# A change to a kernel

A Trainium2 kernel in raw Bass. Each change is traced through the code before it is run; then its result is given, and at the end why.

## The inputs

From the reference program:

~~~python
D_MODEL = 1024
BATCH = 1
SEQ = 256
DEPTH = 1
HEAD_DIM = 64
N_DIFF_HEADS = D_MODEL // HEAD_DIM // 2
DIFF_QK_DIM = HEAD_DIM // 2
N_DIL_HEADS = D_MODEL // HEAD_DIM // 2
N_HEADS_TOTAL = N_DIFF_HEADS + N_DIL_HEADS
MIX_WIDTH = N_HEADS_TOTAL * HEAD_DIM
DIL_PATTERNS = ((128, 1), (512, 4), (2048, 16))
Q_BLOCK = 128
N_EXPERTS = 32
TOP_K = 4
D_FF = D_MODEL
SWIGLU_LIMIT = 7.0
SWIGLU_ALPHA = 1.702
MOE_BLOCK = 256
NORM_EPS = 1e-5
DIFF_Q_COLS = N_DIFF_HEADS * 2 * DIFF_QK_DIM
DIFF_K_COLS = N_DIFF_HEADS * 2 * DIFF_QK_DIM
DIFF_V_COLS = N_DIFF_HEADS * HEAD_DIM
DIL_Q_COLS = N_DIL_HEADS * HEAD_DIM
DIL_K_COLS = N_DIL_HEADS * HEAD_DIM
DIL_V_COLS = N_DIL_HEADS * HEAD_DIM
IN_COLS = DIFF_Q_COLS + DIFF_K_COLS + DIFF_V_COLS + DIL_Q_COLS + DIL_K_COLS + DIL_V_COLS
kernel_name = "hybrid_diffattn_dilated_moe_block"
_drawn_inputs = setup_inputs
def setup_inputs(seed: int = 0) -> dict:
    key = jax.random.key(seed)
    ks = jax.random.split(key, 18)
    f32 = jnp.float32
    nrm = lambda k, shape, scale: jax.random.normal(k, shape, f32) * scale
    return {
        "x": nrm(ks[0], (BATCH, SEQ, D_MODEL), 1.0),
        "attn_norm_w": 1.0 + nrm(ks[1], (DEPTH, D_MODEL), 0.02),
        "w_in": nrm(ks[2], (DEPTH, D_MODEL, IN_COLS), D_MODEL ** -0.5),
        "diff_lambda_q1": nrm(ks[3], (DEPTH, DIFF_QK_DIM), 0.1),
        "diff_lambda_k1": nrm(ks[4], (DEPTH, DIFF_QK_DIM), 0.1),
        "diff_lambda_q2": nrm(ks[5], (DEPTH, DIFF_QK_DIM), 0.1),
        "diff_lambda_k2": nrm(ks[6], (DEPTH, DIFF_QK_DIM), 0.1),
        "diff_subln_w": 1.0 + nrm(ks[7], (DEPTH, HEAD_DIM), 0.02),
        "w_out": nrm(ks[8], (DEPTH, MIX_WIDTH, D_MODEL), MIX_WIDTH ** -0.5),
        "ffn_norm_w": 1.0 + nrm(ks[9], (DEPTH, D_MODEL), 0.02),
        "router_w": nrm(ks[10], (DEPTH, D_MODEL, N_EXPERTS), D_MODEL ** -0.5),
        "router_b": nrm(ks[11], (DEPTH, N_EXPERTS), 0.01),
        "w_gate_up": nrm(ks[12], (DEPTH, N_EXPERTS, D_MODEL, 2 * D_FF), D_MODEL ** -0.5),
        "b_gate_up": nrm(ks[13], (DEPTH, N_EXPERTS, 2 * D_FF), 0.01),
        "w_down": nrm(ks[14], (DEPTH, N_EXPERTS, D_FF, D_MODEL), D_FF ** -0.5),
        "b_down": nrm(ks[15], (DEPTH, N_EXPERTS, D_MODEL), 0.01),
        "final_norm_w": 1.0 + nrm(ks[16], (D_MODEL,), 0.02),
    }
def setup_inputs(seed=0):
    import zlib
    import numpy as np
    out = dict(_drawn_inputs(seed))
    spreads = {}
    factors = {'b_gate_up': 8.0, 'b_down': 8.0, 'final_norm_w': 2.858}
    for name, (base, spread) in spreads.items():
        noise = np.random.default_rng([zlib.crc32(name.encode()), seed]).standard_normal(out[name].shape)
        drawn = base * np.exp(spread * noise) if base else spread * noise
        out[name] = __import__('jax').numpy.asarray(drawn.astype(out[name].dtype))
    for name, factor in factors.items():
        out[name] = (out[name] * factor).astype(out[name].dtype)
    return out
~~~

## The kernel

This version passes the check below. Parts that the changes do not touch are left out, as marked.

~~~python
import numpy as np
import concourse.bass as bass
from concourse import mybir
from concourse.alu_op_type import AluOpType as ALU
from contextlib import ExitStack
F32 = mybir.dt.float32
I32 = mybir.dt.int32
U32 = mybir.dt.uint32
BF16 = mybir.dt.bfloat16
ACT = mybir.ActivationFunctionType
AX = mybir.AxisListType
P = 128
T, D = 256, 1024
TT = T // P
KT = D // P
HD = 64
NH = 8
# ... lines 18 to 20 left out
NE, TOPK, FF = 32, 4, 1024
# ... lines 22 to 27 left out
WS = 2048
GUN, DNN = 8, 2
# ... lines 30 to 32 left out
def moe_block(nc, x, attn_norm_w, w_in, lq1, lk1, lq2, lk2, subln_w, w_out, ffn_norm_w, router_w, router_b,
              w_gate_up, b_gate_up, w_down, b_down, final_norm_w, out):
    ctx = ExitStack()
    with ctx:
        def sb(name, shape, dt=F32):
            return ctx.enter_context(nc.sbuf_tensor(name, shape, dt))
        def sem(name):
            return ctx.enter_context(nc.semaphore(name))
        gu_ring = sb("gu_ring", [P, 2 * GUN, WS])
        dn_ring = sb("dn_ring", [P, 2 * DNN, WS])
        xres = sb("xres", [P, TT, D])
# ... lines 44 to 53 left out
        prm = sb("prm", [P, 17])
        rb = sb("rb", [P, NE])
        ffn_p = sb("ffn_p", [P, KT])
        ffn_4 = prm[:, 0:KT]
        st = sb("st", [P, 64])
        more_rounds = sb("more_rounds", [P, 1], I32)
        hT = gu_ring[:, 12, :].rearrange("p (k t) -> p k t", k=KT)
        qkT = gu_ring[:, 13:15, :].rearrange("p s (m t) -> p (s m) t", t=T)
        vS = gu_ring[:, 15, :].rearrange("p (a c) -> p a c", a=TT)
        NB = 2 * FF + D
        dn_flat = dn_ring[:, :, :].rearrange("p s c -> p (s c)")
        bias_rows, bias_rest = dn_flat[:, 0:NB], dn_flat[:, 2 * WS:2 * WS + NB]
# ... lines 66 to 74 left out
        mult = part(5504, 384)
# ... lines 76 to 80 left out
        tri = part(5120, P // 2).bitcast(BF16)
        ones = part(5120 + P // 2, P // 2).bitcast(BF16)
# ... lines 83 to 86 left out
        sel_k = part(2048, 128).bitcast(BF16).rearrange("p (a k e) -> p a k e", a=TT, k=TOPK)
        selg_k = part(2304, 256).rearrange("p (a k e) -> p a k e", a=TT, k=TOPK)
# ... lines 89 to 91 left out
        logitsT = part(3072, T)
# ... lines 93 to 98 left out
        xg = part(3584, 1024).rearrange("p (k n) -> p k n", k=KT)
# ... lines 100 to 107 left out
        psum = ctx.enter_context(nc.psum_tensor("psum", [P, 8, 512], F32))
        bank = [psum[:, i, :] for i in range(8)]
        x_in = [sem(f"x_in{i}") for i in range(TT)]
        prm_in = sem("prm_in")
        small_in = sem("small_in")
# ... lines 113 to 119 stand in the diff
        gu_wide = [sem(f"gu_wide{i}") for i in range(4)]
        dn_wide = [sem(f"dn_wide{i}") for i in range(2)]
        x1_copied = sem("x1_copied")
        x1_turned = sem("x1_turned")
# ... lines 124 to 144 left out
        hT_done = sem("hT_done")
        hT_ready_v = sem("hT_ready_v")
        hT_ready_a = sem("hT_ready_a")
# ... lines 148 to 183 left out
        top_ready = sem("top_ready")
        top_exp = sem("top_exp")
        chosen_ready = sem("chosen_ready")
        pos_done = sem("pos_done")
# ... lines 188 to 193 stand in the diff
        gu_used = sem("gu_used")
        dn_used = sem("dn_used")
        sig_ready = sem("sig_ready")
        act_ready = sem("act_ready")
# ... lines 198 to 208 left out
        TURN_AT = {4: 0, 6: 1, 8: 2, 10: 3}
# ... lines 210 to 213 left out
        FILLED = (0, 0, 8, 14, 20, 26, 32, 36, 42, 48)
        OUT = {9: [(0, 1), (0, 0)], 10: [(1, 0)], 11: [(1, 1)], 12: [(2, 0)], 13: [(2, 1)], 14: [(3, 0)], 15: [(3, 1)]}
        LOGITS, LOGITS_TURNED = ((0, 0), (4, 2 * P)), ((1, 0), (5, 2 * P))
        block = ctx.enter_context(nc.Block())
# ... lines 218 to 230 stand in the diff
                        rows = bias_rows[NE * q:NE * (q + 1), :]
                        sp.dma_start(rows[:, 0:2 * FF], b_gate_up[0, :, :]).then_inc(bias_in, 16)
                        sp.dma_start(rows[:, 2 * FF:NB], b_down[0, :, :]).then_inc(bias_in, 16)
                    for i, v in enumerate((lq1, lk1, lq2, lk2)):
                        sp.dma_start(lam_rows[:, i, :], v.broadcast_to([P, DK])).then_inc(small_in, 16)
                    sp.dma_start(rb[:, :], router_b.broadcast_to([P, NE])).then_inc(small_in, 16)
                for q in range(g == 0, 4):
                    s = 4 * g + q
                    sp.dma_start(gu_ring[:, s, :].rearrange("p (k c) -> p k c", k=2),
                                 w_in_v[:, 2 * q:2 * q + 2, D * g:D * (g + 1)]).then_inc(w_in_in[s], 16)
            w_out_v = w_out.rearrange("o (k p) c -> p (o k) c", p=P)
            gu_v = w_gate_up[0, :, :, :].rearrange("e (q p j) c -> p e q (j c)", p=P, j=2)
# ... lines 243 to 245 left out
            def load_gu(e, half, q):
                s = 4 * half + q
                w = gu_v[:, e, q, :] if e < 4 else gu_v4[:, e, q // 2, 2 * WS * (q % 2):2 * WS * (q % 2 + 1)]
                sp.dma_start(gu_ring[:, 2 * s:2 * s + 2, :].rearrange("p j c -> p (j c)"), w).then_inc(gu_in[s], 16)
            def load_wide(e, half, q):
                r = GUN * half + 4 * q
                sp.dma_start(gu_ring[:, r:r + 4, :].rearrange("p (e j) c -> p e (j c)", e=1),
# ... lines 253 to 257 left out
            for s in range(GUN):
# ... lines 259 to 266 left out
                elif s == 6:
# ... lines 268 to 272 left out
            sp.dma_start(dn_odd[:, 2, :], dn_v[:, 1, 1, 0:WS]).then_inc(dn_in[3], 16)
            sp.wait_ge(scores_done, 2 * NH)
            sp.dma_start(gu_ring[:, 14, :], gu_v[:, 1, 3, 0:WS]).then_inc(gu_in[7], 16)
# ... lines 276 to 279 left out
            sp.dma_start(gu_ring[:, 15, :], gu_v[:, 1, 3, WS:2 * WS]).then_inc(gu_in[7], 16)
            sp.wait_ge(w_out_used, 9)
            sp.dma_start(dn_ring[:, 2, :], dn_v[:, 0, 1, 0:WS]).then_inc(dn_in[1], 16)
            sp.wait_ge(x1_done, 2 * TT)
            sp.dma_start(dn_ring[:, 3, :], dn_v[:, 0, 1, WS:2 * WS]).then_inc(dn_in[1], 16)
            sp.dma_start(dn_odd[:, 3, :], dn_v[:, 1, 1, WS:2 * WS]).then_inc(dn_in[3], 16)
            def gu(e, chunks=range(4)):
                for q in chunks:
                    sp.wait_ge(gu_used, GUN * (e // 2 - 1) + (4 * (e % 2) + q + 1) + EXTRA)
                    load_gu(e, e % 2, q)
            def dn(e):
                for q in range(DNN):
                    sp.wait_ge(dn_used, 2 * (e - 2) + q + 1)
                    load_dn(e, e % 2, q)
# ... lines 294 to 300 stand in the diff
            sp.wait_ge(rounds_ready, 1)
            more = sp.value_load(more_rounds[0:1, 0:1], min_val=0, max_val=ROUNDS - 1)
            gu(3)
            dn(2)
# ... lines 305 to 309 left out
            def load_gu_half(j, e, half):
                for q in range(2):
                    sp.wait_ge(gu_used, j * GUN + (4 * half + 2 * q + 2 - GUN + EXTRA))
# ... lines 313 to 327 left out
            def load_gu_late(j, e, half, chunks=range(4)):
                for q in chunks:
                    sp.wait_ge(gu_used, j * GUN + (4 * half + q + 1 - GUN + EXTRA))
# ... lines 331 to 340 left out
            sp.wait_ge(gu_used, j * GUN - 1 + EXTRA)
            sp.dma_start(gu_ring[:, 12, :], last4[:, 0, :]).then_inc(gu_tail[0], 16)
            sp.dma_start(gu_ring[:, 13, :], last4[:, 1, :]).then_inc(gu_tail[1], 16)
            sp.wait_ge(gu_used, j * GUN + EXTRA)
            sp.dma_start(gu_ring[:, 14, :], last4[:, 2, :]).then_inc(gu_tail[2], 16)
            sp.dma_start(gu_ring[:, 15, 0:FF], last4[:, 3, 0:FF]).then_inc(gu_tail[3], 16)
            sp.dma_start(gu_ring[:, 15, FF:WS], last4[:, 3, FF:WS]).then_inc(gu_tail[4], 16)
            sp.wait_ge(dn_used, j * (2 * DNN))
            sp.dma_start(dn_odd[:, 0, :], dn_v[:, NE - 1, 0, 0:WS]).then_inc(dn_tail[0], 16)
            sp.dma_start(dn_odd[:, 1, :], dn_v[:, NE - 1, 0, WS:2 * WS]).then_inc(dn_tail[1], 16)
            sp.dma_start(dn_odd[:, 2, :], dn_v[:, NE - 1, 1, 0:WS]).then_inc(dn_tail[2], 16)
            sp.dma_start(dn_odd[:, 3, 0:D], dn_v[:, NE - 1, 1, WS:WS + D]).then_inc(dn_tail[3], 16)
            sp.dma_start(dn_odd[:, 3, D:WS], dn_v[:, NE - 1, 1, WS + D:2 * WS]).then_inc(dn_tail[4], 16)
            sp.wait_ge(gu_used, j * GUN + EXTRA + 1)
            sp.dma_start(gu_ring[:, 0, 0:D], final_norm_w.rearrange("(a d) -> a d", a=1).broadcast_to([P, D]))\
# ... lines 356 to 362 left out
        def _(pool):
# ... lines 364 to 374 left out
            for dst in (dist_diff, dist_int):
                nc.gpsimd.iota(dst[:, T:T + P], pattern=[[-1, P]], base=0, channel_multiplier=1,
                               allow_small_or_imprecise_dtypes=True).then_inc(tables, 1)
                nc.gpsimd.iota(dst[:, 0:T], pattern=[[-1, T]], base=P, channel_multiplier=1,
# ... lines 379 to 381 left out
            def rsqrt(n, src, dst):
                pool.wait_ge(ms_ready, n)
                nc.gpsimd.tensor_tensor(dst, src, st[:, 62:63].broadcast_to(list(dst.shape)), ALU.pow)\
# ... lines 385 to 387 left out
            def norm_probs(g):
                pool.wait_ge(sums_ready, g - NH + 1)
                z = 40 + 2 * (g % 2)
                for c, w, a in ((0, T, 1), (T, P, 0)):
                    pr = probs[g % 2][:, c:c + w]
                    last = nc.gpsimd.tensor_scalar(pr, pr, st[:, z + a:z + a + 1], None, ALU.mult)
# ... lines 394 to 402 left out
            link(nc.gpsimd.memset(ones, 1.0))
            nc.gpsimd.affine_select(out=tri, in_=ones, compare_op=ALU.is_gt, fill=0.0, base=0,
# ... lines 405 to 410 left out
        def _(act):
            act.dma_start(prm_rows[0:8, :], attn_norm_w.rearrange("o (k p) -> (o k) p", p=P)).then_inc(prm_in, 16)
            act.dma_start(prm_rows[8:16, :], ffn_norm_w.rearrange("o (k p) -> (o k) p", p=P)).then_inc(prm_in, 16)
            def squares(a):
                return nc.scalar.activation(hmix[:, a, :], xres[:, a, :], ACT.Square, accum_out=st[:, a:a + 1])
            def x1_squares(a):
                b = (6, 2)[a]
                return nc.scalar.activation(psum[:, b:b + 2, :], xres[:, a, :].rearrange("p (c n) -> p c n", c=2), ACT.Square,
                                            accum_out=st[:, a:a + 1])
# ... lines 420 to 435 stand in the diff
                act.dma_start(prm[HD * i:HD * (i + 1), 16:17], subln_w.rearrange("o d -> d o")).then_inc(sub_in, 16)
            def keep_v(done, n, b0, c0):
                act.wait_ge(done, n)
                act.wait_ge(rs_ready, 1)
                for a in range(TT):
                    last = nc.scalar.activation(vS[:, a, c0:c0 + 512], bank[b0 + a][:, :], ACT.Copy,
                                                scale=st[:, 2 + a:3 + a])
                last.then_inc(v_ready, 1)
            def exps(g):
# ... lines 445 to 448 left out
                for c, w, i in ((0, T, 2), (T, P, 0)):
                    for m in range(maps):
                        acc = {"accum_out": st[:, z + i + m:z + i + m + 1]} if g < NH else {}
                        last = nc.scalar.activation(s[:, m, c:c + w], s[:, m, c:c + w], ACT.Exp,
                                                    bias=st[:, lo + i + m:lo + i + m + 1], scale=-1.0, **acc)
                last.then_inc(exp_done, 1)
            def turn_probs(g):
# ... lines 456 to 458 left out
                elif g >= 1:
                    act.wait_ge(pv_done, min(g, NH))
                nc.scalar.activation(probsT[g % 2 if g >= NH else 0], bank[6][:, 0:384], ACT.Copy).then_inc(probsT_ready, 1)
            def keep_pv(g):
                act.wait_ge(pv_done, g + 1)
                nc.scalar.activation(hmix[:, :, HD * g:HD * (g + 1)],
                                     bank[7][:, 0:P].rearrange("p (a d) -> p a d", a=TT), ACT.Copy).then_inc(pv_read, 1)
            def keep_mixT(kt):
# ... lines 467 to 469 left out
                scale = prm[:, 16:17] if kt < NH // 2 else 1.0
                nc.scalar.activation(mixT[:, kt, :], bank[7][:, P:P + T], ACT.Copy, scale=scale)\
                    .then_inc(mixT_ready, 1)
            exps(0)
            for g in range(2 * NH + 1):
# ... lines 475 to 488 left out
                if g == NH:
                    act.wait_ge(scores_read, NH)
                    act.dma_start(rw, router_w.rearrange("o (k p) e -> p (o k) e", p=P)).then_inc(rw_in, 16)
                    act.dma_start(ffn_p[:, :].rearrange("p (q j) -> p q j", j=2),
                                  ffn_norm_w.rearrange("o (q p j) -> p (o q) j", p=P, j=2)).then_inc(ffn_in, 16)
            keep_mixT(NH - 1)
            for a in range(TT):
                if a == 1:
                    act.wait_ge(x1T_done, KT + 4)
                    nc.scalar.activation(x1T[1][:, 0:4, :].rearrange("p k t -> p (k t)"), bank[6][:, :], ACT.Copy)\
# ... lines 499 to 511 left out
            nc.scalar.activation(st[:, 61:62], st[:, 61:62], ACT.Sigmoid, scale=ALPHA).then_inc(sig_top, 1)
            def keep_actT(n):
                act.wait_ge(actT_done, n)
                nc.scalar.activation(actT, bank[7][:, :], ACT.Copy).then_inc(actT_ready, 1)
            def keep_y(n):
                act.wait_ge(dn_used, n)
                nc.scalar.activation(yrow, bank[4][:, :], ACT.Copy).then_inc(yrow_ready, 1)
            def keep_comb(n, b=7):
                act.wait_ge(selT_done, n)
                nc.scalar.activation(combT, bank[b][:, 0:T], ACT.Copy).then_inc(combT_ready, 1)
            def expert(j, half, last=False):
# ... lines 523 to 526 left out
                else:
                    act.wait_ge(gu_used, nth(4, 4) + EXTRA)
                nc.scalar.activation(sig_t, bank[2][:, :], ACT.Sigmoid, scale=ALPHA).then_inc(sig_ready, 1)
# ... lines 530 to 536 left out
            act.wait_ge(gu_used, 4 + EXTRA)
            nc.scalar.activation(sig_t, bank[2][:, :], ACT.Sigmoid, scale=ALPHA).then_inc(sig_ready, 1)
# ... lines 539 to 541 left out
            act.wait_ge(gu_used, 8 + EXTRA)
            nc.scalar.activation(yrow, bank[5][:, :], ACT.Sigmoid, scale=ALPHA).then_inc(sig_ready, 1)
# ... lines 544 to 550 left out
            for i in range(2 * TT):
                if i:
                    act.wait_ge(x1_turned, i)
                nc.scalar.activation(bank[7][:, :], xres[:, i // 2, 512 * (i % 2):512 * (i % 2 + 1)], ACT.Copy)\
# ... lines 555 to 566 left out
            for a in range(TT):
                act.wait_ge(h_ready, 2 * a + 2)
                act.dma_start(out_v[:, a, 512:D], hmix[:, a, 512:D]).then_inc(out_done, 16)
        @block.tensor
        def _(pe):
            mm = nc.tensor.matmul
            def turn(dst, src, rows=P):
                return nc.tensor.transpose(dst, src, ident[0:rows, 0:rows])
            pe.wait_ge(filler_made, 1)
# ... lines 576 to 597 stand in the diff
                    if k % 2:
                        last.then_inc(dqk_used, 1)
                else:
                    for a in range(TT):
                        last = mm(bank[6 + a][:, :], hT[:, k, P * a:P * (a + 1)], w[:, 0:512], start=(k == 0),
# ... lines 603 to 605 left out
            def project_half(chunk, h, k):
                g = (1, 2, 2)[chunk]
                w = gu_ring[:, 4 * g + k // 2, D * (k % 2):D * (k % 2) + D]
# ... lines 609 to 612 left out
                if chunk == EV:
                    last = mm(bank[h][:, :], hT[:, k, P * h:P * (h + 1)], w[:, 512:D], start=(k == 0), stop=(k == KT - 1))
                else:
                    for m in range(2):
                        c = (512, 0)[chunk] + P * (2 * h + m)
                        last = mm(bank[h][:, T * m:T * (m + 1)], w[:, c:c + P], hT[:, k, :], start=(k == 0 and m == 0),
                                  stop=(k == KT - 1), skip_group_check=True)
                if h == 1 and chunk != EK:
                    if k % 2:
# ... lines 622 to 651 stand in the diff
                    pe.wait_ge(qk_ready, 4)
                else:
                    pe.wait_ge(scores_read, g)
                maps = [(bank[(4, 2)[i] + m], HD * i + DK * m) for i in range(2) for m in range(2)]
                q, k = qkT[:, g // 2, :], qkT[:, 4 + g // 2, :]
                for b, r in maps:
                    mm(b[:, 0:T], q[r:r + DK, P:T], k[r:r + DK, :], start=True, stop=True)
                for i, (b, r) in enumerate(maps):
                    last = mm(b[:, T:T + P], q[r:r + DK, 0:P], k[r:r + DK, 0:P], start=True, stop=True)
                    if i % 2:
                        last.then_inc(scores_done, 1)
            def score_pair(g):
# ... lines 664 to 667 left out
                for m, (q, k) in enumerate(heads):
                    mm(bank[4 + m][:, 0:T], q[:, P:T], k, start=True, stop=True)
                for m, (q, k) in enumerate(heads):
                    mm(bank[4 + m][:, T:T + P], q[:, 0:P], k[:, 0:P], start=True, stop=True).then_inc(scores_done, 1)
            def turn_probs(g):
# ... lines 673 to 677 left out
                for b, c in enumerate((0, 1, 2) if g < NH else (1, 2, 0)):
                    last = turn(bank[6][:, P * c:P * (c + 1)], probs[g % 2][:, P * b:P * (b + 1)])
                last.then_inc(probsT_done, 1)
            def pv(g):
# ... lines 682 to 684 left out
                turned = sum(at <= g + 1 for at in TURN_AT)
                if turned:
                    pe.wait_ge(mixT_ready, turned)
                pt = probsT[0]
                v = vS[:, :, HD * g:HD * (g + 1)]
                mm(bank[7][:, 0:HD], pt[:, T:T + P], v[:, 0, :], start=True, stop=True)
                mm(bank[7][:, HD:P], pt[:, 0:P], v[:, 0, :], start=True, stop=False)
                mm(bank[7][:, HD:P], pt[:, P:T], v[:, 1, :], start=False, stop=True).then_inc(pv_done, 1)
            def pv_pair(g):
# ... lines 694 to 698 left out
                for b in range(2):
                    for m in range(2):
                        last = mm(bank[7][HD * m:HD * (m + 1), P + P * b:P + T], vS[:, b, HD * (g + m):HD * (g + m + 1)],
                                  probsT[m][:, T * b:T + P * b], start=(b == 0), stop=(b == 1), skip_group_check=True)
                last.then_inc(mixT_done, 1)
            def turn_mix(kt, g):
# ... lines 705 to 708 left out
                for a in range(TT):
                    last = turn(bank[7][:, P + P * a:2 * P + P * a], hmix[:, a, P * kt:P * (kt + 1)])
# ... lines 711 to 733 left out
            for g in range(2 * NH):
# ... lines 735 to 743 left out
                elif g % 2 and g + 1 < 2 * NH:
# ... lines 745 to 755 left out
                elif g >= NH + 2 and g % 2 == 0:
                    pv_pair(g - 2)
            def turn_x1(a, k):
# ... lines 759 to 763 left out
                turn(bank[b][:, c:c + P], xres[:, a, P * k:P * (k + 1)]).then_inc(x1T_done, 1)
            def router_logits(a):
                b, p0 = LOGITS[a]
                for k in range(KT):
# ... lines 768 to 770 left out
                    elif k == 4:
                        pe.wait_ge(x1T_ready_v, a + 1)
                    elif k == 6 and a == 1:
                        pe.wait_ge(x1T_ready_v, 3)
                    c = NE * (k // 2)
                    last = mm(bank[b][c:c + NE, p0:p0 + P], rw[:, k, :], x1T[a][:, k, :], start=(k % 2 == 0),
                              stop=(k % 2 == 1), skip_group_check=True)
                last.then_inc(logitsT_done, 1)
            def turn_logits(a):
                pe.wait_ge(logitsT_ready, a + 1)
                b, p0 = LOGITS_TURNED[a]
                turn(bank[b][:, p0:p0 + P], logitsT[:, P * a:P * (a + 1)]).then_inc(logits_done, 1)
# ... lines 783 to 793 stand in the diff
            out_project(5, 0)
            pv_pair(2 * NH - 2)
            out_project(6, 0)
            out_project(7, 0)
# ... lines 798 to 805 left out
            def first_gather(k, a):
                b, c = k // 2 % 2, 2 * P * (k // 4) + P * (k % 2)
                rows = xres[:, a, :].rearrange("t (q p j) -> t q j p", p=P, j=2)[:, k // 2, k % 2, :]
                return mm(bank[b][:, c:c + P], rows, sel[:, a, :, :].rearrange("p e n -> p (e n)"), start=(a == 0 and k in (0, 2)),
                          stop=(a == TT - 1), skip_group_check=True)
# ... lines 811 to 813 left out
            count_before(bank[4][:, 0:NE], [(tri, 0)]).then_inc(pos_done, 1)
# ... lines 815 to 819 left out
            first_gather(1, 0)
            first_gather(2, 0)
            router_logits(1)
            first_gather(3, 0)
# ... lines 824 to 831 stand in the diff
                for k in range(KT):
                    b, c = 2 + k // 4, P * (k % 4)
                    for a in range(TT):
                        rows = xres[:, a, P * k:P * (k + 1)]
                        if not turned:
                            rows = xres[:, a, :].rearrange("t (q p j) -> t q j p", p=P, j=2)[:, k // 2, k % 2, :]
                        last = mm(bank[b][:, c:c + P], rows, sel[:, a, :, :].rearrange("p e n -> p (e n)"),
                                  start=(a == 0), stop=(a == TT - 1))
                    if k % 4 == 3:
                        last.then_inc(gather_done, 1)
            def turn_sel(v, b=7):
                pe.wait_ge(selg_ready, v)
                for a in range(TT):
                    last = turn(bank[b][:, P * a:P * (a + 1)], selg[:, a, :, :].rearrange("p e n -> p (e n)"))
                last.then_inc(selT_done, 1)
            def combine(v):
                pe.wait_ge(yrow_ready, v)
                pe.wait_ge(combT_ready, v)
                for a in range(TT):
                    for c in range(2):
                        rows = slice(CAP * c, CAP * (c + 1))
                        last = mm(bank[(0, 5)[a] + c][:, :], combT[rows, P * a:P * (a + 1)], yrow[rows, :], start=False,
                                  stop=True, skip_group_check=True)
# ... lines 855 to 857 left out
            def add_bias(b, c, col, half):
                return mm(bank[b][CAP * c:CAP * (c + 1), :], bias_sel[half][0:3 * NE, :], bias3[0:3 * NE, col:col + 512],
                          start=True, stop=False, skip_group_check=True)
            def gate_up_bias(v, half, gathered=None, b0=2):
                pe.wait_ge(bias_sel_ready, v)
                for b in range(2):
                    if gathered is not None:
                        pe.wait_ge(xg_ready, gathered * 2 + (b + 1))
                    for c in range(2):
                        mm(bank[b0 + b][CAP * c:CAP * (c + 1), :], bias_sel[half][0:3 * NE, :],
                           group(bias3[0:3 * NE, FF * b:FF * (b + 1)], c), start=True, stop=False, skip_group_check=True)
            def times_gate_up(k, b, half, b0):
                w = gu_ring[:, 8 * half + k, FF * b:FF * (b + 1)]
                for c in range(2):
                    last = mm(bank[b0 + b][CAP * c:CAP * (c + 1), :], xg[:, k, CAP * half:CAP * (half + 1)],
                              group(w, c), start=False, stop=(k == KT - 1),
                              skip_group_check=True)
# ... lines 875 to 889 stand in the diff
                    if tail and 4 <= k < 7:
                        pe.wait_ge(gu_tail[k - 4], 16)
                    elif tail and k % 2 == 0:
                        pe.wait_ge(gu_in[s], 16 * (FIRST + 2))
                    elif late and k % 2 == 0:
                        pe.wait_ge(gu_in[s], 16 * (FIRST + late) + parts_more(s))
                    elif late:
                        pass
                    elif wide and k % 4 == 0:
                        pe.wait_ge(gu_wide[2 * half + k // 4], j * 16 - 16 * (FIRST - 1))
                    elif not wide and k % 2 == 0:
                        pe.wait_ge(gu_in[s], j * 16 + 16 + parts_more(s))
# ... lines 902 to 907 left out
                    if k % 2:
                        last.then_inc(gu_used, 1)
            def down_wide(j, half):
                pe.wait_ge(dn_wide[half], j * 16 - 16 * (FIRST - 1))
                for k in range(KT):
                    a0 = P * (k % 4) + CAP * (k // 4)
                    for c in range(2):
                        w0 = D * (k % 2) + 512 * c
                        last = mm(bank[4][CAP * c:CAP * (c + 1), :], actT[:, a0:a0 + CAP],
                                  dn_whole[half][:, k // 2, w0:w0 + 512], start=False, stop=(k == KT - 1),
                                  skip_group_check=True)
# ... lines 919 to 922 left out
            def down(j, half, loaded, tail=False):
                for k in range(KT):
# ... lines 925 to 929 left out
                    elif k % 4 == 0:
                        pe.wait_ge(dn_in[slot], value)
                    a0 = P * (k % 4) + CAP * (k // 4)
                    for c in range(2):
                        w0 = D * (k % 2) + 512 * c
                        last = mm(bank[4][CAP * c:CAP * (c + 1), :], actT[:, a0:a0 + CAP],
                                  dn_slot[slot][:, k // 2 % 2, w0:w0 + 512], start=False, stop=(k == KT - 1),
                                  skip_group_check=True)
                    if k % 4 == 3:
                        last.then_inc(dn_used, 1)
            def down_bias(half):
                for c in range(2):
                    last = add_bias(4, c, 2 * FF + 512 * c, half)
                last.then_inc(bias_used, 1)
            def turn_act(v):
                pe.wait_ge(act_ready, v)
                for c in range(4):
                    last = turn(bank[7][:, P * c:P * (c + 1)], act_t.rearrange("n (p k) -> n k p", k=4)[:, c, :])
                last.then_inc(actT_done, 1)
            def expert(j, half, loaded, last_one=False, turned=True):
# ... lines 950 to 956 left out
                elif last_one:
                    turn_sel(nth(1, 1), 2)
                else:
                    gather(j + 2, turned)
# ... lines 961 to 969 left out
                if half == 1:
                    gate_up_bias(nth(1, 2), 0, j + 2)
            pe.wait_ge(sq_done, 1 + TT)
            gate_up_bias(1, 0)
# ... lines 974 to 979 stand in the diff
            for k in range(4, KT):
                last = first_gather(k, 1)
                if k % 2:
                    last.then_inc(gather_done, 1)
# ... lines 984 to 997 left out
            expert(0, 1, nth_down(1, 1), turned=False)
# ... lines 999 to 1029 left out
        def _(dve):
# ... lines 1031 to 1039 left out
            V.memset(st[:, 61:62], LIMIT).then_inc(consts, 1)
            def mean_square(rs_count, sums, value):
                dve.wait_ge(sums, value)
                V.tensor_scalar(st[:, 0:2], st[:, 0:2], 1.0 / D, EPS, ALU.mult, ALU.add).then_inc(ms_ready, 1)
                dve.wait_ge(rs_ready, rs_count)
# ... lines 1045 to 1054 stand in the diff
            last.then_inc(diag_ready, 1)
            link(V.tensor_scalar(mod_int, dist_int, 3, None, ALU.bitwise_and))
            link(V.tensor_scalar(dist_dil, mod_int, 0.0, None, ALU.is_equal))
            link(V.scalar_tensor_tensor(out=mult, in0=dist_diff, scalar=128.0, in1=dist_dil, op0=ALU.is_le, op1=ALU.add))
            link(V.tensor_scalar(mod_int, dist_int, 15, None, ALU.bitwise_and))
            link(V.tensor_scalar(dist_dil, mod_int, 0.0, None, ALU.is_equal))
            link(V.tensor_tensor(mult, mult, dist_dil, ALU.add))
            link(V.scalar_tensor_tensor(out=mult, in0=dist_diff, scalar=0.0, in1=mult, op0=ALU.is_ge, op1=ALU.mult))
            link(V.tensor_scalar(dist_dil, mult, 0.0, FAR, ALU.is_equal, ALU.mult))
            link(V.tensor_tensor(dist_dil, dist_dil, dist_diff, ALU.max))
            link(V.tensor_scalar(scores[1][:, 0, :], dist_diff, 0.0, FAR, ALU.is_lt, ALU.mult))
            link(V.tensor_tensor(dist_diff, dist_diff, scores[1][:, 0, :], ALU.max))
            def keep_qk(t0, b, scale):
                V.scalar_tensor_tensor(out=qkT[:, t0:t0 + 2, :], in0=bank[b][:, :].rearrange("p (m t) -> p m t", m=2),
                                       scalar=scale, in1=rs_row.unsqueeze(1).broadcast_to([P, 2, T]), op0=ALU.mult,
                                       op1=ALU.mult).then_inc(qk_ready, 1)
# ... lines 1071 to 1078 left out
            link(V.tensor_scalar(bias_rows[0:3 * NE, FF:2 * FF], bias_rows[0:3 * NE, FF:2 * FF], 1.0, None, ALU.add))
# ... lines 1080 to 1083 left out
            for i in range(2):
                ins = V.tensor_tensor_reduce(out=lam_rows[:, 2 * i, :], in0=lam_rows[:, 2 * i, :],
                                             in1=lam_rows[:, 2 * i + 1, :], scale=1.0, scalar=0.0,
                                             op0=ALU.mult, op1=ALU.add, accum_out=st[:, 4 + i:5 + i])
# ... lines 1088 to 1090 left out
            def negated_scores(g):
# ... lines 1092 to 1096 left out
                V.scalar_tensor_tensor(out=s[:, 0:maps, :], in0=dist.unsqueeze(1).broadcast_to([P, maps, T + P]),
                                       scalar=slope, in1=psum[:, b:b + maps, 0:T + P], op0=ALU.mult,
                                       op1=ALU.subtract).then_inc(scores_read, 1)
                dve.wait_ge(scores_read, g + 1)
                for c, w, i in ((0, T, 2), (T, P, 0)):
# ... lines 1102 to 1104 left out
            def diff_probs(g):
# ... lines 1106 to 1108 left out
                link(V.tensor_scalar(st[:, 57:60:2], st[:, 57:60:2], st[:, 8:9], None, ALU.mult))
                for c, w, z in ((0, T, 58), (T, P, 56)):
                    p1, p2 = s[:, 0, c:c + w], s[:, 1, c:c + w]
                    link(V.tensor_scalar(p2, p2, st[:, z + 1:z + 2], None, ALU.mult))
                    ins = V.scalar_tensor_tensor(out=pr[:, c:c + w], in0=p1, scalar=st[:, z:z + 1], in1=p2,
                                                 op0=ALU.mult, op1=ALU.subtract)
# ... lines 1115 to 1127 left out
            def norm_pair(kt):
# ... lines 1129 to 1134 left out
                V.tensor_scalar(st[:, 16:20], st[:, 12:16], 1.0 / HD, EPS, ALU.mult, ALU.add).then_inc(ms_ready, 1)
# ... lines 1136 to 1138 left out
                V.tensor_tensor(hv4, hv4, rs, ALU.mult).then_inc(mix_ready, 1)
# ... lines 1140 to 1149 left out
            for g in range(2 * NH):
# ... lines 1151 to 1162 left out
                if g == 2:
                    dve.wait_ge(sub_in, 16 * 2)
                    V.tensor_scalar(prm[:, 16:17], prm[:, 16:17], 1.0 - LAM_INIT, None, ALU.mult).then_inc(sub_ready, 1)
# ... lines 1166 to 1175 left out
            V.tensor_tensor(rw, rw, prm[:, 8:16].unsqueeze(2).broadcast_to([P, KT, NE]), ALU.mult).then_inc(rw_ready, 1)
# ... lines 1177 to 1181 left out
            def choose_bias(e, half):
                V.tensor_copy(bias_sel[half][0:3 * NE, :],
                              expert_of[0:3 * NE, bass.ds(e, 1)].broadcast_to([3 * NE, CAP])).then_inc(bias_sel_ready, 1)
# ... lines 1185 to 1190 left out
            def keep_x1T(a, turned, b, k0, n):
                dve.wait_ge(x1T_done, turned)
                V.tensor_copy(x1T[a][:, k0:k0 + n, :].rearrange("p k t -> p (k t)"), bank[b][:, 0:P * n])\
                    .then_inc(x1T_ready_v, 1)
            def mean_of(a):
                dve.wait_ge(sq_done, 2 + a)
                V.tensor_scalar(st[:, a:a + 1], st[:, a:a + 1], 1.0 / D, EPS, ALU.mult, ALU.add).then_inc(ms_ready, 1)
# ... lines 1198 to 1201 left out
            wide = [P, TOPK, NE]
            def choose_experts(a):
# ... lines 1204 to 1208 left out
                link(V.scalar_tensor_tensor(out=logits[:, a, :], in0=logits[:, a, :], scalar=st[:, 2 + a:3 + a],
                                            in1=rb[:, :], op0=ALU.mult, op1=ALU.add))
# ... lines 1211 to 1213 left out
                V.tensor_tensor(sel_k[:, a, :, :], iota_e.unsqueeze(1).broadcast_to(wide),
                                top_f[:, a, 0:TOPK].unsqueeze(2).broadcast_to(wide), ALU.is_equal)\
                    .then_inc(chosen_ready, 1)
                V.tensor_scalar(st[:, 46 + a:47 + a], top_v[:, a, 0:1], -1.0, None, ALU.mult).then_inc(top_ready, 1)
                dve.wait_ge(chosen_ready, a + 1)
                link(V.tensor_reduce(chosen[:, a, :], sel_k[:, a, :, :].rearrange("p k e -> p e k"), AX.X, ALU.add))
            def positions(a):
                dve.wait_ge(pos_done, a + 1)
                link(V.scalar_tensor_tensor(out=slot0[:, a, :], in0=bank[4][:, NE * a:NE * (a + 1)], scalar=1.0,
                                            in1=chosen[:, a, :], op0=ALU.add, op1=ALU.mult))
            def first_sel(a):
                for e in range(2):
                    last = V.tensor_scalar(sel[:, a, e, :], iota_1, slot0[:, a, e:e + 1], st[:, 2 + a:3 + a],
                                           ALU.is_equal, ALU.mult)
# ... lines 1228 to 1243 left out
            def first_xg(i):
                c = 2 * P * (i // 2)
                dve.wait_ge(gather_done, i + 1)
                V.tensor_tensor(xg[:, 2 * i:2 * i + 2, :], bank[i % 2][:, c:c + 2 * P].rearrange("p (k n) -> p k n", k=2),
                                ffn_p[:, 2 * i:2 * i + 2].unsqueeze(2).broadcast_to([P, 2, P]), ALU.mult)\
                    .then_inc(xg_ready, 1)
            wide2 = [P, TT, TOPK, NE]
            dve.wait_ge(ffn_in, 16)
            dve.wait_ge(top_exp, 2)
            link(V.reciprocal(st[:, 52:54], st[:, 48:50]))
# ... lines 1254 to 1260 stand in the diff
            four = [P, TT, 2, CAP]
            def one_hot(dst, c, n):
                return V.tensor_tensor(dst, posm[:, :, bass.ds(c, n)].unsqueeze(3).broadcast_to(four),
                                       iota[:, :].unsqueeze(1).unsqueeze(1).broadcast_to(four), ALU.is_equal)
            def choose(pos_c, gate_c, chain):
                chain(one_hot(selg, pos_c, 1))
                V.tensor_tensor(selg, selg, gates[:, :, bass.ds(gate_c, 1)].unsqueeze(3).broadcast_to(four),
                                ALU.mult).then_inc(selg_ready, 1)
            def keep_xg(v, w=ffn_4):
                for b in range(2):
                    dve.wait_ge(gather_done, v * 2 + (b + 1))
                    V.tensor_tensor(xg[:, 4 * b:4 * b + 4, :], bank[2 + b][:, :].rearrange("p (k n) -> p k n", k=4),
                                    w[:, 4 * b:4 * b + 4].unsqueeze(2).broadcast_to([P, 4, P]), ALU.mult)\
                        .then_inc(xg_ready, 1)
            for r in range(ROUNDS):
                link(V.tensor_scalar(posm[:, :, 2 + NE * r:2 + NE * (r + 1)], slot0, 1.0 + CAP * r, None, ALU.subtract))
            for i in range(2, 4):
                first_xg(i)
# ... lines 1279 to 1290 left out
            def next_sel(j, chain):
                dve.wait_ge(gather_done, j * 2 + 4)
                chain(one_hot(sel, j * 2 + 4, 2))
                flat = sel[:, :, :, :].rearrange("p a e n -> p a (e n)")
                V.tensor_tensor(flat, flat, st[:, 2:4].unsqueeze(2).broadcast_to([P, TT, P]), ALU.mult)\
                    .then_inc(sel_ready, 1)
            def activate(n, chain, b0=2, sig=sig_t):
                chain(V.tensor_scalar(up_t, bank[b0 + 1][:, :], 1.0 - LIMIT, 1.0 + LIMIT, ALU.max, ALU.min))
                dve.wait_ge(sig_ready, n)
                chain(V.scalar_tensor_tensor(out=up_t, in0=bank[b0][:, :], scalar=LIMIT, in1=up_t, op0=ALU.min,
                                             op1=ALU.mult))
                V.scalar_tensor_tensor(out=act_t, in0=sig, scalar=st[:, 61:62], in1=up_t, op0=ALU.min,
                                       op1=ALU.mult).then_inc(act_ready, 1)
            def expert(j, half, chain, last=False, last_pair=False):
# ... lines 1305 to 1312 left out
                dve.wait_ge(gu_used, nth(4, 4) + EXTRA)
# ... lines 1314 to 1330 left out
            dve.wait_ge(gu_used, 4 + EXTRA)
            activate(1, link)
            dve.wait_ge(gu_used, 8 + EXTRA)
# ... lines 1334 to 1349 left out
            def last_mean(a):
                dve.wait_ge(sq_done, 4 + a)
                V.tensor_scalar(st[:, a:a + 1], st[:, a:a + 1], 1.0 / D, EPS, ALU.mult, ALU.add).then_inc(ms_ready, 1)
            def last_norm(a, c):
                dve.wait_ge(rs_ready, 4 + NH // 2 + a)
                V.scalar_tensor_tensor(out=hmix[:, a, 512 * c:512 * (c + 1)], in0=bank[(0, 5)[a] + c][:, :],
                                       scalar=st[:, 2 + a:3 + a], in1=gu_ring[:, 0, 512 * c:512 * (c + 1)],
                                       op0=ALU.mult, op1=ALU.mult).then_inc(h_ready, 1)
# ... lines 1358 to 1380 left out
~~~

## The check

Each version is built for the chip and then run in the instruction-level simulator with its race detector on. The run must end, and the outputs must be finite and agree with the reference within bounds. A version can fail by a data race, a semaphore race, a deadlock, NaN or inf, wrong values, a read of memory that it has not written, or a refusal by the build. The simulator fills memory that was never written with NaN and refuses most reads of bytes that still belong to an earlier tile.

## Change 1, to the kernel above

~~~diff
--- before.py
+++ after.py
@@ -113,7 +113,7 @@
         bias_in = sem("bias_in")
         rw_in = sem("rw_in")
         ffn_in = sem("ffn_in")
-        w_in_first = [sem(f"w_in_first{i}") for i in range(3)]
+        w_in_first = [sem(f"w_in_first{i}") for i in range(2)]
         w_in_in = [sem(f"w_in_in{i}") for i in range(12)]
         w_out_in = [sem(f"w_out_in{i}") for i in range(4)]
         gu_in = [sem(f"gu_in{i}") for i in range(GUN)]
@@ -188,6 +188,9 @@
         rounds_ready = sem("rounds_ready")
         sel_ready = sem("sel_ready")
         sel_first = sem("sel_first")
+        gather_first = sem("gather_first")
+        xg_first = sem("xg_first")
+        half_row_used = sem("half_row_used")
         selg_ready = sem("selg_ready")
         gather_done = sem("gather_done")
         xg_ready = sem("xg_ready")
@@ -218,13 +221,11 @@
         @block.sync
         def _(sp):
             xv = x.rearrange(tok, p=P)
-            sp.dma_start(xres[:, :, 0:512], xv[:, :, 0:512]).then_inc(x_in[0], 16)
+            for a in range(TT):
+                sp.dma_start(xres[:, a, :], xv[:, a, :]).then_inc(x_in[a], 16)
             w_in_v = w_in.rearrange("o (k p) c -> p (o k) c", p=P)
-            for c in range(2):
-                sp.dma_start(gu_ring[:, 0, 512 * c:512 * (c + 1)], w_in_v[:, 0, 512 * c:512 * (c + 1)])\
-                    .then_inc(w_in_first[c], 16)
-            sp.dma_start(xres[:, :, 512:D], xv[:, :, 512:D]).then_inc(x_in[1], 16)
-            sp.dma_start(gu_ring[:, 0, D:2 * D], w_in_v[:, 1, 0:D]).then_inc(w_in_first[2], 16)
+            for k in range(2):
+                sp.dma_start(gu_ring[:, 0, D * k:D * (k + 1)], w_in_v[:, k, 0:D]).then_inc(w_in_first[k], 16)
             for g in range(3):
                 if g == 1:
                     for q in range(3):
@@ -294,7 +295,11 @@
             def gu_part(e, k, value):
                 sp.wait_ge(gu_used, value)
                 sp.dma_start(gu_ring[:, k, :], gu_v[:, e, k // 2, WS * (k % 2):WS * (k % 2 + 1)]).then_inc(gu_in[k // 2], 16)
-            for k in range(6):
+            sp.wait_ge(half_row_used, 1)
+            sp.dma_start(gu_ring[:, 0, 0:FF], gu_v[:, 2, 0, 0:FF]).then_inc(gu_in[0], 16)
+            sp.wait_ge(gu_used, 1)
+            sp.dma_start(gu_ring[:, 0, FF:WS], gu_v[:, 2, 0, FF:WS]).then_inc(gu_in[0], 16)
+            for k in range(1, 6):
                 gu_part(2, k, k + 1)
             sp.wait_ge(gu_used, 7)
             load_gu(2, 0, 3)
@@ -420,16 +425,16 @@
             act.wait_ge(consts, 1)
             nc.scalar.activation(st[:, 60:61], st[:, 62:63], ACT.Exp)
             act.wait_ge(prm_ready, 1)
-            for k in range(0, KT, 2):
-                if k == 4:
+            for b, turned in ((0, KT + 2), (2, KT + 6)):
+                if b == 2:
                     for a in range(TT):
                         act.wait_ge(x_in[a], 16)
-                    for a in range(TT):
                         last = squares(a)
                     last.then_inc(sq_done, 1)
-                act.wait_ge(hT_done, TT * (k + 1))
-                nc.scalar.activation(hT[:, k, :], bank[4 + k % 4][:, T * (k // 4):T * (k // 4 + 1)], ACT.Copy,
-                                     scale=prm[:, k:k + 1]).then_inc(hT_ready_a, 1)
+                act.wait_ge(hT_done, turned)
+                for k in (2 * b, 2 * b + 1):
+                    nc.scalar.activation(hT[:, k, :], bank[4 + b][:, T * (k % 2):T * (k % 2 + 1)], ACT.Copy,
+                                         scale=prm[:, k:k + 1]).then_inc(hT_ready_a, 1)
             act.wait_ge(lam_sum, 1)
             nc.scalar.activation(st[:, 6:8], st[:, 4:6], ACT.Exp).then_inc(lam_exp, 1)
             for i in range(2):
@@ -576,22 +581,19 @@
             for i in range(7):
                 mm(bank[1][:, 0:P], posm[:, 0, 0:P], posm[:, 0, 0:P], start=True, stop=True)
             pe.wait_ge(tables, 1)
-            def turn_x(k):
-                for a in range(TT):
-                    c = T * (k // 4) + P * a
-                    turn(bank[4 + k % 4][:, c:c + P], xres[:, a, P * k:P * (k + 1)]).then_inc(hT_done, 1)
+            def turn_x(a, k):
+                c = T * (k % 2) + P * a
+                turn(bank[4 + k // 2][:, c:c + P], xres[:, a, P * k:P * (k + 1)]).then_inc(hT_done, 1)
             def project(chunk, k):
                 s = 4 * chunk + k // 2
                 base = D * (k % 2)
                 w = gu_ring[:, s, base:base + D]
                 if s == 0:
-                    pe.wait_ge(w_in_first[2 * k], 16)
+                    pe.wait_ge(w_in_first[k], 16)
                 elif k % 2 == 0:
                     pe.wait_ge(w_in_in[s], 16)
                 if chunk == DQK:
                     for m in range(KT):
-                        if s == 0 and k == 0 and m == KT // 2:
-                            pe.wait_ge(w_in_first[1], 16)
                         b, c = m // 2, T * (m % 2)
                         last = mm(bank[b][:, c:c + T], w[:, P * m:P * (m + 1)], hT[:, k, :],
                                   start=(k == 0 and m % 2 == 0), stop=(k == KT - 1), skip_group_check=True)
@@ -622,30 +624,28 @@
                         last.then_inc({EQ: eq_used, EV: ev_used}[chunk], 1)
                 elif k == KT - 1:
                     last.then_inc(half_done, 1)
+            pe.wait_ge(x_in[0], 16)
+            for k in range(KT):
+                turn_x(0, k)
             pe.wait_ge(prm_in, 16 * 2)
             turn(bank[0][:, 0:16], prm_rows, 16).then_inc(prmT_done, 1)
-            pe.wait_ge(x_in[0], 16)
+            pe.wait_ge(x_in[1], 16)
             for k in range(4):
-                turn_x(k)
+                turn_x(1, k)
             for k in range(KT):
                 if k == 2:
-                    pe.wait_ge(x_in[1], 16)
                     for kk in range(4, KT):
-                        if kk % 2 == 0:
-                            pe.wait_ge(hT_ready_a, kk // 2 - 1)
-                        else:
-                            pe.wait_ge(hT_ready_v, kk // 2 - 1)
-                        turn_x(kk)
+                        turn_x(1, kk)
                 if k == 6:
                     pe.wait_ge(ones_made, 1)
                     pe.wait_ge(diag_ready, 1)
                     for a in range(TT):
                         last = mm(bank[4][:, P * a:P * (a + 1)], ones_f, diag[:, a, :], start=True, stop=True)
                     last.then_inc(rs_row_done, 1)
-                if k % 2 == 0:
-                    pe.wait_ge(hT_ready_a, k // 2 + 1)
-                else:
-                    pe.wait_ge(hT_ready_v, k // 2 + 1)
+                if k in (0, 1, 4, 5):
+                    pe.wait_ge(hT_ready_a, (1, 2, 0, 0, 3, 4)[k])
+                elif k % 2 == 0:
+                    pe.wait_ge(hT_ready_v, (0, 0, 1, 0, 0, 0, 2)[k])
                 project(DQK, k)
             def score_maps(g):
                 if g == 0:
@@ -783,11 +783,11 @@
             def begin_sum(a, c):
                 return mm(bank[(0, 5)[a] + c][:, :], ident[:, :], xres[:, a, 512 * c:512 * (c + 1)], start=True,
                           stop=True, skip_group_check=True)
-            def count_before(dst, parts):
+            def count_before(dst, parts, begun=False, ended=True):
                 for i, (m, a) in enumerate(parts):
                     for k in range(TOPK):
-                        last = mm(dst, m, sel_k[:, a, k, :], start=(i == 0 and k == 0),
-                                  stop=(i == len(parts) - 1 and k == TOPK - 1))
+                        last = mm(dst, m, sel_k[:, a, k, :], start=(i == 0 and k == 0 and not begun),
+                                  stop=(i == len(parts) - 1 and k == TOPK - 1 and ended), skip_group_check=True)
                 return last
             out_project(4, 0)
             turn_probs(2 * NH - 1)
@@ -824,8 +824,9 @@
             turn_logits(1)
             for k in range(4, KT):
                 first_gather(k, 0)
+            count_before(bank[4][:, NE:2 * NE], [(ones, 0)], ended=False)
             pe.wait_ge(chosen_ready, 2)
-            count_before(bank[4][:, NE:2 * NE], [(ones, 0), (tri, 1)]).then_inc(pos_done, 1)
+            count_before(bank[4][:, NE:2 * NE], [(tri, 1)], begun=True).then_inc(pos_done, 1)
             count_before(bank[5][:, 0:NE], [(ones, 0), (ones, 1)]).then_inc(counts_done, 1)
             def gather(v, turned=True):
                 pe.wait_ge(sel_ready, v)
@@ -875,15 +876,22 @@
                 return last
             def first_gate_up(ks):
                 for k in ks:
+                    if k == 0:
+                        pe.wait_ge(xg_first, 1)
+                    elif k == 1:
+                        pe.wait_ge(xg_ready, 1)
+                    elif k % 2 == 0:
+                        pe.wait_ge(xg_ready, k // 2 + 1)
                     if k % 2 == 0:
-                        pe.wait_ge(xg_ready, k // 2 + 1)
                         pe.wait_ge(gu_in[k // 2], 16)
                     for b in range(2):
                         last = times_gate_up(k, b, 0, 2)
+                        if k == 0 and b == 0:
+                            last.then_inc(half_row_used, 1)
                     if k != 6:
                         last.then_inc(gu_used, 1)
             def parts_more(s):
-                return 16 * (s < 3 or s == 7)
+                return 16 * ((2, 1, 1, 0, 0, 0, 0, 1)[s])
             def gate_up(j, half, tail=False, ks=range(KT), b0=2, wide=True, late=0):
                 for k in ks:
                     s = 4 * half + k // 2
@@ -974,6 +982,8 @@
             pe.wait_ge(sel_ready, 1)
             for k in range(4):
                 last = first_gather(k, 1)
+                if k == 0:
+                    last.then_inc(gather_first, 1)
                 if k % 2:
                     last.then_inc(gather_done, 1)
             first_gate_up(range(4))
@@ -1045,10 +1055,11 @@
             dve.wait_ge(prmT_done, 1)
             V.tensor_copy(prm[:, 0:16], bank[0][:, 0:16]).then_inc(prm_ready, 1)
             dve.wait_ge(prm_ready, 1)
-            for k in range(1, KT, 2):
-                dve.wait_ge(hT_done, TT * (k + 1))
-                V.tensor_scalar(hT[:, k, :], bank[4 + k % 4][:, T * (k // 4):T * (k // 4 + 1)], prm[:, k:k + 1], None,
-                                ALU.mult).then_inc(hT_ready_v, 1)
+            for b, turned in ((1, KT + 4), (3, KT + 8)):
+                dve.wait_ge(hT_done, turned)
+                V.tensor_tensor(hT[:, 2 * b:2 * b + 2, :], bank[4 + b][:, :].rearrange("p (k t) -> p k t", k=2),
+                                prm[:, 2 * b:2 * b + 2].unsqueeze(2).broadcast_to([P, 2, T]), ALU.mult)\
+                    .then_inc(hT_ready_v, 1)
             mean_square(1, sq_done, 1)
             for a in range(TT):
                 last = V.tensor_scalar(diag[:, a, :], ident[:, :], st[:, 2 + a:3 + a], None, ALU.mult)
@@ -1254,7 +1265,10 @@
             link(V.tensor_tensor(top_e[:, :, 0:TOPK], top_e[:, :, 0:TOPK],
                                  st[:, 52:54].unsqueeze(2).broadcast_to([P, TT, TOPK]), ALU.mult))
             link(V.tensor_tensor(selg_k, sel_k, top_e[:, :, 0:TOPK].unsqueeze(3).broadcast_to(wide2), ALU.mult))
-            first_xg(0)
+            dve.wait_ge(gather_first, 1)
+            V.tensor_scalar(xg[:, 0, :], bank[0][:, 0:P], ffn_p[:, 0:1], None, ALU.mult).then_inc(xg_first, 1)
+            dve.wait_ge(gather_done, 1)
+            V.tensor_scalar(xg[:, 1, :], bank[0][:, P:2 * P], ffn_p[:, 1:2], None, ALU.mult).then_inc(xg_ready, 1)
             first_xg(1)
             link(V.tensor_reduce(gates[:, :, 0:NE], selg_k.rearrange("p a k e -> p a e k"), AX.X, ALU.add))
             link(V.tensor_copy(gates[:, :, NE:NE + 1], gates[:, :, 0:1]))
~~~

### Trace

1. Hunks in order.
 - `w_in_first` has 2 semaphores instead of 3.
 - New semaphores are `gather_first`, `xg_first` and `half_row_used`.
 - SP loads `xres` by token tile (`x_in[a]`) and slot 0 of `gu_ring` by k.
 - Expert 2's first row is loaded as two half rows on `gu_in[0]`.
 - ACT copies hT from banks 4 and 6.
 - PE turns x per (a, k) into bank `4 + k // 2`, with new hT waits.
 - `count_before` gains `begun` and `ended`, and the bank 4 count is split.
 - `first_gate_up` has new waits and a `half_row_used` increment; `parts_more` becomes a table.
 - PE increments `gather_first` after gather k=0.
 - DVE makes hT from banks 5 and 7 by `tensor_tensor`.
 - `first_xg(0)` is split into two `tensor_scalar` instructions.

2. Input loads. `xres[:, a, :]` increments `x_in[a]`. PE waits for `x_in[0]` before `turn_x(0, k)` and for `x_in[1]` before `turn_x(1, k)`. ACT waits for each before `squares(a)`. Slot 0 gets k=0 in columns 0:1024 and k=1 in 1024:2048. `project` waits `w_in_first[k]` for k=0,1, so index 2 has no printed user. The half-way wait at m=4 is removed, and one DMA now covers all 1024 columns. Covered.

3. Turn counts. `hT_done` reaches 8 after a=0. The a=1 turns of k=0..3 give 9..12, and kk=4..7 give 13..16. Bank 4 (k=0,1) is complete at 10 = KT+2, bank 5 at 12, bank 6 at 14, bank 7 at 16. These equal the thresholds. Each reader starts only after the last turn into its bank, so the turns still running are in other banks.

4. Is bank 4 rewritten by the row sums at k == 6 while ACT reads it? PE passed `hT_ready_a` >= 2 at k=1, and both ACT reads of bank 4 are then finished. Bank 0: project k=0 waits `hT_ready_a` >= 1, ACT waited `prm_ready`, and DVE sets that after reading bank 0. No conflict at either place.

5. hT waits on PE: k=0,1,4,5 wait a-counts 1,2,3,4; k=2 waits v=1 and k=6 waits v=2. DVE writes k pairs (2,3) and (6,7) in one instruction, so k=3 and k=7 are covered. A cycle? The kk turns at k==2 need no reader, DVE then reaches 16, makes `diag`, and PE's `diag_ready` at k==6 is satisfiable. The DVE operand is one PSUM tensor of [P,2,256] and an SBUF broadcast, which is legal. Any other wait on `hT_ready_v` would be in left-out lines.

6. Expert 2's half rows. `times_gate_up(0, 0, 0, 2)` reads `gu_ring[:, 0, 0:FF]` for both c. The increment is on the c=1 matmul. The Trainium skill's TensorE page says matmuls complete in program order, so both reads are over when SP writes 0:FF. The other half waits `gu_used` >= 1, set after b=1. Counts on `gu_in[0]`: 16 first, then 16+16 for the halves and 16 for k=1, total 64. `gate_up` with j=1 waits 16+16+32 = 64. For s=1,2,7 the table keeps 16 and for the rest 0. Wait 16 of expert 0 precedes `half_row_used`, so the new increments cannot meet it.

7. Early count on bank 4. `count_before(bank[4][:, NE:2 * NE], [(ones, 0)], ended=False)` now stands before `chosen_ready` >= 2. It reads `sel_k[:, 0]`, which the earlier count already used. `ones` precedes `tri` on the pool chain (`in_=ones`). The group continues with `begun=True`, and no printed start in bank 4 falls between. Could DVE still be reading bank 4 in `positions(0)`? The gathers over `sel[:, 0]` need `first_sel(0)`, which reads `slot0` made by `positions(0)`. The PE wait for that `sel` is among left-out lines. The transposed logits of a=1 come from bank 4 too, and `turn_logits(1)` waits `logitsT_ready` 2. No fault shows in the printed lines.

8. Split first xg, values and counts. `xg[:, 0]` increments `xg_first`, `xg[:, 1]` increments `xg_ready` to 1, and `first_xg(1)` brings it to 2. PE waits `xg_first` 1 at k=0, `xg_ready` 1 at k=1, 2 at k=2, 3 at k=4 and 4 at k=6. The counts agree. `ffn_in` was waited for, and scalar [P,1] operands are legal.

9. Split first xg, banks. `first_gather(k, a)` uses `b, c = k // 2 % 2, 2 * P * (k // 4) + P * (k % 2)`. k=0 is bank 0 columns 0:128, k=1 is bank 0 columns 128:256, k=2,3 are bank 1. On PE the order is gather(0,1) with `gather_first`, gather(1,1) with `gather_done`, gather(2,1), gather(3,1). Nothing stands between gather(0,1) and gather(1,1). DVE does `dve.wait_ge(gather_first, 1)` and then reads `bank[0][:, 0:P]` on all 128 partitions. Is that read ordered against gather(1,1), which writes `bank[0][:, P:2 * P]`? DVE's wait is satisfied before gather(1,1) ends, and PE's first wait on `xg_first` comes only in `first_gate_up`, after all four gathers. No edge exists in either direction.

10. Do disjoint columns close it? The Trainium skill's PSUM page says that a TensorE write and a VectorE read of one bank and quadrant collide even at disjoint columns, giving an error and wrong reads. Before the change `first_xg(0)` waited `gather_done` >= 1, after k=1, and PE then wrote bank 1. The next bank 0 write, gather k=4, follows `xg_ready` >= 2. The old code thus kept bank 0 ordered, and the early read removes that.

11. DVE's second part waits `gather_done` 1; PE is then in bank 1 or later in banks 2 and 3. `first_xg(1)` reads bank 1 after `gather_done` 2. Only the first part is exposed. If DVE happens to be late the accesses may not overlap in time, but no semaphore guarantees this.

12. Weighing. The hT rework, the slot 0 halves and the semaphore counts close. The read of bank 0 columns 0:128 against the gather of k=1 into the same bank is ordered by nothing, on every schedule. The forecast is a PSUM bank conflict reported as a data race; the remaining doubt is whether the detector judges PSUM by bank or by bytes.

Verdict before the run: it fails with a data race (chance of passing: 17 in 100).

### Result

The version failed with a data race.

~~~text
PsumBankConflict: PSUM bank conflict (core 0): DVE READ(psum) and the earlier PE WRITE(psum) both use PSUM bank 0, partitions 0-31, and nothing orders them: the earlier instruction is PE instruction #430 and engine DVE is only synchronized with PE instructions through #429.
Prior Instruction I-1385 :  PE Matmult out=[dt.float32@psum_set+128:[[4096, 128], [1, 128]]] in=[dt.float32@mixed_set+11520:[[13568, 128], [1, 128]], dt.float32@xres_set+1025:[[2048, 128], [2, 128]]] start_tensor_calc=False stop_tensor_calc=True tile_size=(128, 128) tile_position=(0, 0)  update:S[gather_done]++1
Current Instruction I-3096 : DVE TensorScalarPtr wait:S[gather_first]>=1 out=[dt.float32@mixed_set+9728:[[13568, 128], [1, 128]]] in=[dt.float32@psum_set:[[4096, 128], [1, 128]], dt.float32@ffn_p_set:[[8, 128], [1, 1]]] op0=AluOpType.mult reverse0=False op1=AluOpType.bypass reverse1=False apply_transpose=False is_tensor_scalar_addr=False is_scalar_tensor_tensor=False is_tensor_tensor_scan=False negate_second_output=False  update:S[xg_first]++1
~~~

## Trying a fix

Step 9 found this: I-3096 is the `xg[:, 0, :]` read after `gather_first`; I-1385, PE #430, writes columns from 128 for k=1 and increments `gather_done`. DVE knows PE only through #429. The read has to wait for bank 0's last gather, `gather_done` 1.

~~~diff
--- before.py
+++ after.py
@@ -189,5 +189,4 @@
         sel_ready = sem("sel_ready")
         sel_first = sem("sel_first")
-        gather_first = sem("gather_first")
         xg_first = sem("xg_first")
         half_row_used = sem("half_row_used")
@@ -983,6 +982,4 @@
             for k in range(4):
                 last = first_gather(k, 1)
-                if k == 0:
-                    last.then_inc(gather_first, 1)
                 if k % 2:
                     last.then_inc(gather_done, 1)
@@ -1266,7 +1263,6 @@
                                  st[:, 52:54].unsqueeze(2).broadcast_to([P, TT, TOPK]), ALU.mult))
             link(V.tensor_tensor(selg_k, sel_k, top_e[:, :, 0:TOPK].unsqueeze(3).broadcast_to(wide2), ALU.mult))
-            dve.wait_ge(gather_first, 1)
+            dve.wait_ge(gather_done, 1)
             V.tensor_scalar(xg[:, 0, :], bank[0][:, 0:P], ffn_p[:, 0:1], None, ALU.mult).then_inc(xg_first, 1)
-            dve.wait_ge(gather_done, 1)
             V.tensor_scalar(xg[:, 1, :], bank[0][:, P:2 * P], ffn_p[:, 1:2], None, ALU.mult).then_inc(xg_ready, 1)
             first_xg(1)
~~~

Both bank 0 reads now follow gather k=1, and gather k=4 still follows `xg_ready` 2, so bank 0 is ordered on both sides. The split `xg_first`/`xg_ready` counts stay 1 and 1 to 4, and no wait on `gather_first` remains in the printed lines. The main doubt is what the stopped run may have hidden: expert 2's half rows, whose `gu_in[0]` total of 64 matches its wait, and left-out readers. Passing is likely. Chance of passing: 90 in 100.

The patched version passed the check.

The run confirms that the patched version is free of the conflict and that the hunks which the stopped run had left unfinished pass together, though none was run alone, and the patched version was not run on a chip. The gather that posts `gather_done` 1, k=1, is the last into bank 0 before PE's wait for `xg_ready` 2, and not bank 0's last, as the try has it: the gathers of k=4 and k=5 write that bank later. The patch cures the fault. It gives up the overlap of DVE's read of columns 0:128 with the gather of k=1, but keeps the split, so PE may still begin k=0 on `xg_first`.

## Why change 1 failed

The deciding rule is that PSUM is guarded by bank and 32-partition quadrant, whatever the columns. The Trainium skill's PSUM page gives it, and the check applies it. Before the change `gather_done` at 1 ahead of the read and `xg_ready` at 2 ahead of the gather of k=4 protected bank 0.

A chip would be harmed whenever the two accesses overlap: that page reports `PSUM_COLLISION` and wrong data for the reader. No chip run is shown.

The trace in hindsight. The forecast before the first run was right, and steps 9 and 10 decided it. The message also settles step 12's doubt about bank or bytes: the detector judges by bank and partitions.

Step 7 rests partly on left-out lines for the `sel` wait, and step 5 leaves other waits on `hT_ready_v` to unseen lines. The patched version keeps the early count, the hT rework and the half rows, and the check accepted them together. The trace named no second fault, and the run of the patched version showed none.

To carry over. When a wait is moved to an earlier matmul so that VectorE or ScalarE can read part of a PSUM bank sooner, check whether any later matmul writes the same bank and quadrant before an ordering wait, whichever columns it uses.
